# A change to a kernel

A Trainium2 kernel in Tile. Each change is traced through the code before it is run; then its result is given, and at the end why.

## The inputs

From the reference program:

~~~python
D_MODEL = 1024
BATCH = 1
SEQ = 1024
DEPTH = 2
N_EVEN = (DEPTH + 1) // 2
N_ODD = DEPTH // 2
SSD_HEADS = 16
SSD_HEAD_DIM = 64
SSD_INNER = SSD_HEADS * SSD_HEAD_DIM
SSD_GROUPS = 4
SSD_STATE = 128
SSD_CONV = 4
SSD_CONV_PAD = (2, 1)
SSD_CHUNK = 128
SSD_XBC = SSD_INNER + 2 * SSD_GROUPS * SSD_STATE
SC_WIDTH = 1024
SC_CONV = 3
MLA_HEADS = 8
MLA_Q_RANK = 256
MLA_KV_RANK = 128
MLA_NOPE = 64
MLA_ROPE = 32
MLA_V = 64
MLA_WIDTH = MLA_HEADS * MLA_V
ROPE_THETA = 10000.0
ATTN_BLOCK = 128
ATTN_SCALE = (MLA_NOPE + MLA_ROPE) ** -0.5
POOL_WINDOWS = (2, 4, 8, 16)
POOL_GROUP = 128
POOL_WIDTH = POOL_GROUP * len(POOL_WINDOWS)
EPS = 1e-5
ALPHA = (2 * DEPTH) ** 0.25
BETA = (8 * DEPTH) ** -0.25
EVEN_SIZES = (SSD_INNER, SSD_XBC, 2 * SSD_HEADS, SC_WIDTH, SC_WIDTH, SC_WIDTH, SC_WIDTH)
ODD_SIZES = (MLA_Q_RANK, MLA_KV_RANK, MLA_ROPE, MLA_WIDTH, POOL_WIDTH, POOL_WIDTH)
EVEN_PROJ = sum(EVEN_SIZES)
ODD_PROJ = sum(ODD_SIZES)
EVEN_OUT = SSD_INNER + SC_WIDTH
~~~

The reference program's inputs, by name, type and shape:

~~~text
x: float32 [1, 1024, 1024]
positions: int32 [1, 1024]
ev_w_in: float32 [1, 1024, 7200]
ev_conv_w: float32 [1, 4, 2048]
ev_conv_b: float32 [1, 2048]
ev_a_log: float32 [1, 2, 16]
ev_dt_bias: float32 [1, 2, 16]
ev_d_skip: float32 [1, 2, 16]
ev_norm_g: float32 [1, 1024]
ev_sc_conv_w: float32 [1, 3, 1024]
ev_w_out: float32 [1, 2048, 1024]
ev_ln_g: float32 [1, 1024]
ev_ln_b: float32 [1, 1024]
od_w_in: float32 [1, 1024, 1952]
od_q_norm_g: float32 [1, 256]
od_w_uq: float32 [1, 256, 768]
od_kv_norm_g: float32 [1, 128]
od_w_ukv: float32 [1, 128, 1024]
od_pool_w: float32 [1, 4, 128, 128]
od_pool_scale: float32 [1, 512]
od_w_out: float32 [1, 1024, 1024]
od_ln_g: float32 [1, 1024]
od_ln_b: float32 [1, 1024]
~~~

## The kernel

This version passes the check below. Parts that the changes do not touch are left out, as marked.

~~~python
from contextlib import ExitStack
import numpy as np
import concourse.bass as bass
import concourse.tile as tile
from concourse import mybir
from concourse._compat import with_exitstack
F32 = mybir.dt.float32
F32R = mybir.dt.float32r
I32 = mybir.dt.int32
AF = mybir.ActivationFunctionType
ALU = mybir.AluOpType
AX = mybir.AxisListType
PSUM = bass.MemoryType.PSUM
DRAM = bass.MemoryType.DRAM
P = 128
S = 1024
D = 1024
KD = D // P
HALF = 512
NB = S // P
G = 4
HPG = 4
HD = 64
ALPHA = float(np.float32(4 ** 0.25))
EPS = 1e-5
ATT_SCALE = float(np.float32(96 ** -0.5))
POOL_W = (2, 4, 8, 16)
def col_range(key):
    kd = key[0]
    if kd == "X":
        return 1024 + 128 * key[1]
    if kd == "B":
        return 2048 + 128 * key[1]
    if kd == "C":
        return 2560 + 128 * key[1]
    if kd == "br":
        return 3104 + 1024 * key[1] + 128 * key[2]
    raise KeyError(key)
def wtile(inputs, key):
    kd = key[0]
    w0 = np.asarray(inputs["ev_w_in"])[0]
    if kd == "Z":
        t = w0[512 * key[2]:512 * key[2] + 512, 256 * key[1]:256 * key[1] + 256]
        return t.reshape(4, P, 256).transpose(1, 0, 2).reshape(P, 1024)
    if kd == "O":
        return np.asarray(inputs["ev_w_out"])[0][128 * key[1]:128 * key[1] + 128]
    if kd == "I":
        t = np.asarray(inputs["od_w_in"])[0][:, key[1]:key[1] + 128]
    else:
        c = col_range(key)
# ... lines 51 to 58 stand in the diff
ROPE_AT = (2, 2)
L1_ORDER = "t0 l2 t1 l3 t2 l4 t3 l5 m0 l6 m1 l7".split()
# ... lines 61 to 67 stand in the diff
    def tile_steps(key):
        return [("fm", key, kk) for kk in range(KD)]
    def to_front(keys):
        n = 0
        while n < len(queue) and queue[n][2] != 0:
            n += 1
        queue[n:n] = [s for key in keys for s in tile_steps(key)]
    def pull(n):
        for _ in range(min(n, len(queue))):
            ops.append(queue.pop(0))
    for key in (("B", 0), ("C", 0), ("X", 0), ("X", 1)):
        queue += tile_steps(key)
    ops.append(("dt",))
    pull(len(queue))
    for j in range(J0):
        for q in BR_ORDER:
            queue += tile_steps(("br", q, j))
    for g in range(G):
        ops.append(("z0", g))
        pull(FB)
        for i, c in enumerate(C2):
            ops.append(("p2", g, c))
            if g > 0:
                ops.append(("z", g, c))
            pull(F2)
            if (g, i) == ROPE_AT:
                ops.append(("rope",))
            if i > 0:
                ops.append(("p2s", g, C2[i - 1]))
        ops.append(("p2s", g, C2[-1]))
        ops.append(("p2b", g))
        if g + 1 < G:
            to_front([("X", 2 * g + 2), ("X", 2 * g + 3), ("B", g + 1), ("C", g + 1)])
        ops.append(("p3f", g, C3[0]))
        pull(FC)
        for i, c in enumerate(C3):
            if i + 1 < NB:
                ops.append(("p3f", g, C3[i + 1]))
            if g == G - 1 and i == 2:
                ops.append(("tp", 0))
            if g == G - 1 and i == NB - 1:
                ops.append(("tp", 1))
            pull(F3)
            ops.append(("p3b", g, c))
        while any(s[1][0] in ("B", "C", "X") for s in queue):
            pull(1)
    ops.append(("end",))
    ops.append(("tp", 2))
    pull(4)
    ops.append(("tp", 3))
    pull(4)
    ops += [("sw", 0, i) for i in range(SW_N)]
    pull(len(queue))
    ops.append(("sw", 1, 0))
    for n in range(NP):
        for i in range(7):
            ops.append(("sp", n, i))
            if n + 1 < NP and 0 < i + 1 < SW_N:
                ops.append(("sw", n + 1, i + 1))
        if n + 2 < NP:
            ops.append(("sw", n + 2, 0))
        if n in YA_P:
            ops.append(("ya", YA_P.index(n)))
    for c in range(len(YA_P), NB):
        ops.append(("ya", c))
    return ops
SW_N = 6
YA_P = (1, 2)
PAIRS = [p for j in range(J0, 8) for p in ((("br", 1, j), ("br", 2, j)), (("br", 3, j), ("br", 0, j)))]
NP = len(PAIRS)
ODD_ORDER = [c for j in range(4) for c in (928 + 128 * j, 1440 + 128 * j)] + [416 + 128 * j for j in range(4)]
def weight_seq():
    seq = []
    for op in main_plan():
        if op[0] == "z0" and op[1] > 0:
            seq += [("Z", op[1], 0), ("Z", op[1], 1)]
        elif op[0] == "fm" and op[2] == 0:
            seq.append(op[1])
    seq += [("O", kk) for h in range(2) for kk in range(2 * KD)]
    seq += [("I", c) for c in ODD_ORDER]
    return seq
def weight_index():
    idx = {}
    for key in weight_seq() + [("Z", 0, 0), ("Z", 0, 1)] + [key for p in PAIRS for key in p]:
        idx.setdefault(key, len(idx))
    return idx
V_CONVW, V_CONVB, V_SCW, V_NG, V_QG, V_KVG, V_PS, V_N = 0, 64, 80, 104, 112, 114, 115, 119
def pack(inputs):
    f = lambda n: np.asarray(inputs[n])
    x = f("x")[0]
    w = f("ev_w_in")[0]
    w1 = f("od_w_in")[0]
    tiles = [wtile(inputs, key) for key in weight_index()]
    vec = np.zeros((P, V_N), x.dtype)
    cw = f("ev_conv_w")[0]
    vec[:, V_CONVW:V_CONVW + 64] = cw.reshape(4, 16, P).transpose(2, 1, 0).reshape(P, 64)
    vec[:, V_CONVB:V_CONVB + 16] = f("ev_conv_b")[0].reshape(16, P).T
# ... lines 165 to 210 left out
class Weights:
# ... lines 212 to 217 left out
    def load(self, upto):
        while self.loaded < min(upto, self.limit):
            i = self.loaded
            raw = self.pool.tile([P, 1024], F32, name="wraw", tag="wraw", bufs=RAWB)
# ... lines 222 to 224 left out
    def split(self, upto):
        nc = self.k.nc
        while self.done < min(upto, self.limit):
            i = self.done
            self.load(i + 1)
            raw = self.raw.pop(i)
            hi = self.pool.tile([P, 1024], F32R, name="whi", tag="whi", bufs=3)
# ... lines 232 to 241 left out
    def get(self, key):
# ... lines 243 to 246 left out
        return self.out.pop(i)
class K:
    pass
def setup(k):
# ... lines 251 to 253 left out
    k.dram = ctx.enter_context(tc.tile_pool(name="dr", bufs=1, space=DRAM))
# ... lines 255 to 266 left out
    k.pb = ctx.enter_context(tc.tile_pool(name="psb", bufs=4, space=PSUM))
def big(k, name):
    return k.big.tile([P, 4096], F32R, name=name, tag="big")
def view(t, n):
    return t.rearrange("p (a b) -> p a b", a=n)
def cody(v, bits):
    out, rest = [], v
    for b in bits:
        m, e = np.frexp(rest)
        q = np.round(m * 2.0 ** b) / 2.0 ** b * 2.0 ** int(e)
        out.append(float(q))
        rest -= q
    out.append(float(np.float32(rest)))
    return out
def rope_tables(k, tmp):
    nc, a = k.nc, k.a
    V = nc.vector
# ... lines 284 to 290 left out
    V.tensor_copy(out=posf, in_=posi)
    rest = t("ang")
    V.tensor_tensor(out=view(rest, NB), in0=bc_last(posf, 16), in1=bc_mid(invf, 1, NB), op=ALU.mult)
# ... lines 294 to 298 left out
        V.tensor_scalar(out=nn, in0=v, scalar1=float(1.0 / two_pi), scalar2=mag, op0=ALU.mult, op1=ALU.add)
        V.tensor_scalar(out=nn, in0=nn, scalar1=mag, scalar2=None, op0=ALU.subtract)
    nn = t("rnn")
    for i, sh in enumerate((18, 6, None)):
        if sh is not None:
# ... lines 304 to 309 left out
            for cc in cody(c - two_pi if c > np.pi else c, (9, 10)):
                q = t("rq")
                V.tensor_scalar(out=q, in0=top, scalar1=2.0 ** -sh, scalar2=cc, op0=ALU.mult, op1=ALU.mult)
                terms.append(q)
# ... lines 314 to 317 left out
        V.scalar_tensor_tensor(out=ph, in0=nn, scalar=-P1, in1=ph, op0=ALU.mult, op1=ALU.add)
# ... lines 319 to 330 left out
        V.scalar_tensor_tensor(out=acc, in0=nn, scalar=-pc, in1=acc, op0=ALU.mult, op1=ALU.add)
    lim = 3.1415925
    V.tensor_scalar(out=acc, in0=acc, scalar1=lim, scalar2=-lim, op0=ALU.min, op1=ALU.max)
    V.scalar_tensor_tensor(out=nn, in0=acc, scalar=-1.0, in1=acc, op0=ALU.mult, op1=ALU.max)
    V.tensor_scalar(out=nn, in0=nn, scalar1=-1.0, scalar2=float(np.float32(np.pi / 2)), op0=ALU.mult, op1=ALU.add)
    nc.scalar.activation(out=k.sin2[:, :, 16:32], in_=view(acc, NB), func=AF.Sin)
    nc.scalar.activation(out=k.cos2[:, :, 0:16], in_=view(nn, NB), func=AF.Sin)
    V.tensor_copy(out=k.cos2[:, :, 16:32], in_=k.cos2[:, :, 0:16])
    V.tensor_scalar(out=k.sin2[:, :, 0:16], in0=k.sin2[:, :, 16:32], scalar1=-1.0, scalar2=None, op0=ALU.mult)
# ... lines 340 to 351 left out
def dt_chain(k, tp, X):
    nc, a, sp = k.nc, k.a, k.dts_pool
    V = nc.vector
    alog = tp.tile([P, 32], F32, name="alog")
    nc.sync.dma_start(out=alog, in_=a["alog"].partition_broadcast(P))
    dsk = tp.tile([P, 32], F32, name="dsk")
    nc.sync.dma_start(out=dsk, in_=a["dsk"].partition_broadcast(P))
    k.dsum = sp.tile([P, 16], F32, name="dsum")
    V.tensor_tensor(out=k.dsum, in0=dsk[:, 0:16], in1=dsk[:, 16:32], op=ALU.add)
    aexp = tp.tile([P, 32], F32, name="aexp")
    nc.scalar.activation(out=aexp, in_=alog, func=AF.Exp)
    t = lambda nm: tp.tile([P, 256], F32, name=nm)
    e, s, s2, p = t("de"), t("dsv"), t("ds2"), t("dp")
    V.scalar_tensor_tensor(out=e, in0=X, scalar=-1.0, in1=X, op0=ALU.mult, op1=ALU.max)
    nc.scalar.activation(out=e, in_=e, func=AF.Exp, scale=-1.0)
    V.tensor_scalar(out=s, in0=e, scalar1=2.0, scalar2=None, op0=ALU.add)
    V.reciprocal(out=s, in_=s)
    V.tensor_tensor(out=s, in0=s, in1=e, op=ALU.mult)
    V.tensor_tensor(out=s2, in0=s, in1=s, op=ALU.mult)
    V.tensor_scalar(out=p, in0=s2, scalar1=1.0 / 17.0, scalar2=None, op0=ALU.mult)
    for j in range(7, 0, -1):
        V.scalar_tensor_tensor(out=p, in0=p, scalar=1.0 / (2 * j + 1), in1=s2, op0=ALU.add, op1=ALU.mult)
    V.scalar_tensor_tensor(out=p, in0=p, scalar=1.0, in1=s, op0=ALU.add, op1=ALU.mult)
    V.tensor_scalar(out=X, in0=X, scalar1=0.0, scalar2=None, op0=ALU.max)
    dt = k.dtk = sp.tile([P, 256], F32, name="dtk")
    V.scalar_tensor_tensor(out=dt, in0=p, scalar=2.0, in1=X, op0=ALU.mult, op1=ALU.add)
    da = t("da")
    V.scalar_tensor_tensor(out=view(da, NB), in0=view(dt, NB), scalar=-1.0, in1=bc_mid(aexp, 1, NB), op0=ALU.mult, op1=ALU.mult)
    ones = tp.tile([P, P], F32, name="ones")
# ... lines 381 to 387 left out
    k.cs = sp.tile([P, 256], F32, name="cs")
    k.dw = sp.tile([P, 256], F32, name="dw")
    k.ecs = sp.tile([P, 256], F32, name="ecs")
    k.etot = sp.tile([P, 256], F32, name="etot")
    k.eb = sp.tile([P, 256], F32, name="eb")
# ... lines 393 to 396 left out
    V.tensor_tensor(out=dec, in0=cp[:, 256:512], in1=k.cs, op=ALU.subtract)
    nc.scalar.activation(out=dec, in_=dec, func=AF.Exp)
    V.tensor_scalar(out=dt, in0=dt, scalar1=0.25, scalar2=None, op0=ALU.mult)
    V.tensor_tensor(out=k.dw, in0=dec, in1=dt, op=ALU.mult)
    V.tensor_scalar(out=e, in0=dt, scalar1=1e-37, scalar2=None, op0=ALU.max)
    nc.scalar.activation(out=e, in_=e, func=AF.Ln)
    V.tensor_tensor(out=k.eb, in0=e, in1=k.cs, op=ALU.subtract)
    k.ed = sp.tile([P, P], F32, name="ed")
    V.tensor_tensor(out=view(k.ed, NB), in0=view(k.eb, NB)[:, :, 16:32], in1=view(k.eb, NB)[:, :, 0:16], op=ALU.subtract)
# ... lines 406 to 420 left out
def layer0_main(k):
    nc, tc, a = k.nc, k.tc, k.a
    V, A, GP, PE = nc.vector, nc.scalar, nc.gpsimd, nc.tensor
    W = k.W
    k.x1d = k.dram.tile([NB, P, D], F32, name="x1d")
    k.yad = k.dram.tile([NB, P, D], F32, name="yad")
# ... lines 427 to 429 left out
    k.dts_pool = sctx.enter_context(tc.tile_pool(name="dts", bufs=1))
# ... lines 431 to 435 left out
    def xhl(h, kk):
        t = xs[h][kk // 4]
        return t[:, 0, kk % 4, :], t[:, 1, kk % 4, :]
    zdh, zdl = (dtp.tile([P, KD, 288], F32R, name=f"zd{x}") for x in "hl")
    zps = []
    for c in range(NB):
        if c < 4:
            if c % 2 == 0:
                zp = k.pa.tile([P, 1024], F32, name="zdp", tag="pa")
            zps.append(zp[:, HALF * (c % 2):HALF * (c % 2) + 288])
        else:
            zps.append(k.pb.tile([P, 512], F32, name="zdp", tag="pb")[:, 0:288])
        if c % 2 == 1 and c < 4:
            zps.append(view(zp, 2)[:, :, 0:288])
    zpair, zps = [zps[2], zps[5]], zps[0:2] + zps[3:5] + zps[6:]
    for kk in range(KD):
        if kk % 4 == 0:
            zr = view(dtp.tile([P, 1024], F32, name="zraw", tag="zraw", bufs=1), 4)
            zsrc = a["wt"][W.idx["Z", 0, kk // 4]].rearrange("p (k f) -> p k f", k=4)
            nc.sync.dma_start(out=zr[:, 0:1], in_=zsrc[:, 0:1])
        raw = view(W.pool.tile([P, 1024], F32, name="xraw", tag="wraw", bufs=RAWB), 2)
        if kk == 0:
            nc.sync.dma_start(out=raw[:, 0, :], in_=a["xT"][0, :, kk, :])
            nc.sync.dma_start(out=wdt, in_=a["wdt"].rearrange("p k f -> p (k f)"))
            nc.sync.dma_start(out=raw[:, 1, :], in_=a["xT"][1, :, kk, :])
        else:
            nc.sync.dma_start(out=raw, in_=a["xT"][:, :, kk, :].rearrange("h p t -> p h t"))
        if kk % 4 == 0:
            nc.sync.dma_start(out=zr[:, 1:4], in_=zsrc[:, 1:4])
        split(nc, zdh[:, kk, 0:256], zdl[:, kk, 0:256], zr[:, kk % 4], V)
        for h in range(2):
            split(nc, *xhl(h, kk), raw[:, h, :], V)
            if kk + h == 0:
                split(nc, zdh[:, :, 256:288], zdl[:, :, 256:288], view(wdt, KD), V)
        if kk == 1:
            k.load_consts()
        if kk == 5:
            W.load(1)
        for c in range(NB):
            o = (c % 4) * P
            mm3(nc, zps[c], *(t[:, o:o + P] for t in xhl(c // 4, kk)), zdh[:, kk, :], zdl[:, kk, :], kk == 0, kk == KD - 1)
    W.split(1)
    k.cos2 = k.const.tile([P, NB, 32], F32, name="cos2")
    k.sin2 = k.const.tile([P, NB, 32], F32, name="sin2")
    tp = eb4 = dw4 = ecs4 = et4 = dt4 = ed4 = None
    def op_dt():
        nonlocal tp, eb4, dw4, ecs4, et4, dt4, ed4
        st = groups[0]
        zx = big(k, "zx").bitcast(F32)
        st["zs"], st["xtm"] = view(zx[:, 0:2048], NB), view(zx[:, 2048:4096], NB)
        X = dtp.tile([P, 256], F32, name="dx")
        dtb = dtp.tile([P, 32], F32, name="dtb")
        nc.sync.dma_start(out=dtb, in_=a["dtb"].partition_broadcast(P))
        for c, n, p in [(0, 2, zpair[0]), (2, 2, zpair[1])] + [(c, 1, zps[c].unsqueeze(1)) for c in range(4, NB)]:
            V.tensor_tensor(out=view(X, NB)[:, c:c + n], in0=p[:, :, 256:288], in1=bc_mid(dtb, 1, n), op=ALU.add)
            zt = view(cv("zt")[:, 0:256 * n], n)
            A.activation(out=zt, in_=p[:, :, 0:256], func=AF.Tanh, scale=0.5)
            V.scalar_tensor_tensor(out=st["zs"][:, c:c + n], in0=zt, scalar=1.0, in1=p[:, :, 0:256], op0=ALU.add, op1=ALU.mult)
        dt_chain(k, dtp, X)
        dctx.close()
        tp = sctx.enter_context(tc.tile_pool(name="ssdt", bufs=1))
        eb4, dw4, ecs4, et4, dt4 = (t.rearrange("p (c d h) -> p c d h", c=NB, d=2) for t in (k.eb, k.dw, k.ecs, k.etot, k.dtk))
        ed4 = view(k.ed, NB)
    def t4(name):
        return cvp.tile([P, S], F32, name=name, tag="t4", bufs=T4B)
    def t2(name, dt=F32):
        return tp.tile([P, 512], dt, name=name, tag="t2", bufs=T2B)
# ... lines 503 to 509 stand in the diff
        lo = HALF * h
        acc = cv("cacc")
        A.activation(out=acc, in_=ps[:, lo:lo + HALF], func=AF.Identity, bias=k.vec[:, V_CONVB + idx:V_CONVB + idx + 1], scale=w(2))
        for j, sh in ((1, -1), (0, -2), (3, 1)):
            a0 = -sh if h == 0 and sh < 0 else 0
            a1 = HALF - sh if h == 1 and sh > 0 else HALF
            V.scalar_tensor_tensor(out=acc[:, a0:a1], in0=ps[:, lo + a0 + sh:lo + a1 + sh], scalar=w(j), in1=acc[:, a0:a1], op0=ALU.mult, op1=ALU.add)
        th = cv("cth")
        A.activation(out=th, in_=acc, func=AF.Tanh, scale=0.5)
        if dst is None:
            dst = acc
        V.scalar_tensor_tensor(out=dst, in0=th, scalar=1.0, in1=acc, op0=ALU.add, op1=ALU.mult)
        return dst
    br = {}
    def br_conv(u, j):
        hs = [slice(0, HALF), slice(HALF, S)]
        w = lambda i: k.vec[:, V_SCW + 3 * j + i:V_SCW + 3 * j + i + 1]
        br["a"] = []
        for h in range(2):
            acc = cvp.tile([P, 512], F32, name="bra", tag="bra", bufs=2)
            A.mul(out=acc, in_=u[:, hs[h]], mul=w(1))
            for i, sh in ((0, -1), (2, 1)):
                a0 = 1 if h == 0 and sh < 0 else 0
                a1 = HALF - 1 if h == 1 and sh > 0 else HALF
                lo = HALF * h + sh
                V.scalar_tensor_tensor(out=acc[:, a0:a1], in0=u[:, lo + a0:lo + a1], scalar=w(i), in1=acc[:, a0:a1], op0=ALU.mult, op1=ALU.add)
            br["a"].append(acc)
    def fm_finish(key, ps):
        kd = key[0]
        if kd == "X":
            g, j = key[1] // 2, key[1] % 2
            st = groups[g]
            if j == 0 and "xfm" not in st:
                st["xfm"] = view(big(k, "xfm").bitcast(F32), 4)
            for h in range(2):
                conv_half(ps, key[1], st["xfm"][:, j, HALF * h:HALF * h + HALF], h)
        elif kd in ("B", "C"):
            g, q = key[1], "BC".index(kd)
            st = groups[g]
            if "xfm" not in st:
                st["xfm"] = view(big(k, "xfm").bitcast(F32), 4)
            for h in range(2):
                conv_half(ps, 8 + 4 * q + g, st["xfm"][:, 2 + q, HALF * h:HALF * h + HALF], h)
        else:
            q, j = key[1], key[2]
            hs = [slice(0, HALF), slice(HALF, S)]
            if q == 1:
                br["u"] = t4("bru")
                A.copy(out=br["u"], in_=ps)
            elif q == 2:
                u = br["u"]
                V.tensor_tensor(out=u, in0=ps, in1=u, op=ALU.mult)
                br_conv(u, j)
            elif q == 0:
                for h in range(2):
                    V.tensor_tensor(out=br["a"][h], in0=ps[:, hs[h]], in1=br["a"][h], op=ALU.mult)
            else:
                for h in range(2):
                    th = cv("brt")
                    A.activation(out=th, in_=ps[:, hs[h]], func=AF.Tanh, scale=0.5)
                    V.scalar_tensor_tensor(out=th, in0=th, scalar=1.0, in1=ps[:, hs[h]], op0=ALU.add, op1=ALU.mult)
                    acc = br["a"][h]
                    GP.tensor_tensor(out=acc, in0=acc, in1=th, op=ALU.mult)
                    nc.sync.dma_start(out=k.ybd[j, :, hs[h]], in_=acc)
    live = {}
    def op_fm(key, kk):
        if kk == 0:
            live[key] = (W.get(key), k.pa.tile([P, 1024], F32, name="gps", tag="pa"))
        (whi, wlo), ps = live[key]
# ... lines 579 to 583 left out
    def op_z0(g):
        st = groups[g]
        if g > 0:
            st["zw"] = (W.get(("Z", g, 0)), W.get(("Z", g, 1)))
            zx = big(k, "zx").bitcast(F32)
            st["zs"], st["xtm"] = view(zx[:, 0:2048], NB), view(zx[:, 2048:4096], NB)
# ... lines 590 to 592 left out
    def op_z(g, c):
        st = groups[g]
        h, o = c // 4, (c % 4) * P
        ps = k.pb.tile([P, 512], F32, name="zps", tag="pb")[:, 0:256]
        for kk in range(KD):
            wh, wl = st["zw"][kk // 4]
            mm3(nc, ps, *(t[:, o:o + P] for t in xhl(h, kk)), view(wh, 4)[:, kk % 4, :], view(wl, 4)[:, kk % 4, :], kk == 0, kk == KD - 1)
        zt = t1("zt")
        A.activation(out=zt, in_=ps, func=AF.Tanh, scale=0.5)
        V.scalar_tensor_tensor(out=st["zs"][:, c, :], in0=zt, scalar=1.0, in1=ps, op0=ALU.add, op1=ALU.mult)
# ... lines 603 to 608 left out
    def op_p2(g, c):
        st = groups[g]
# ... lines 611 to 615 left out
        A.copy(out=st["xtm"][:, c, :], in_=ps[:, 0:256])
        bhl = t1("bhl", F32R)
        bh, bl = bhl[:, 0:P], bhl[:, P:256]
        split(nc, bh, bl, ps[:, 256:384], V)
        xd = t2("xd")
# ... lines 621 to 624 left out
        xh, xl = t2("xdh", F32R), t2("xdl", F32R)
        split(nc, xh[:, cols], xl[:, cols], xd[:, cols], nc.gpsimd)
        st["s", c] = (bh, bl, xh[:, cols], xl[:, cols])
    def op_p2s(g, c):
        st = groups[g]
        g4 = slice(4 * g, 4 * g + 4)
        hin = st["hin"]
        bh, bl, xh, xl = st.pop(("s", c))
        sps = k.pb.tile([P, 512], F32, name="sps", tag="pb")
        mm3(nc, sps[:, s_cols(c)], bh, bl, xh, xl, True, True)
        for d in range(2):
# ... lines 636 to 640 left out
                V.tensor_tensor(out=dst, in0=src, in1=h_decay(g, c, d), op=ALU.add)
                st["seen", d].add(c)
            elif c == (0, NB - 1)[d]:
                A.copy(out=dst, in_=src)
                st["seen", d].add(c)
            else:
                A.copy(out=dst, in_=src)
                st["late", d].append(c)
    def h_decay(g, c, d):
        o = 256 * d
        hm = t1("hm")
        GP.tensor_tensor(out=view(hm, HPG), in0=view(groups[g]["hin"][:, c, o:o + 256], HPG), in1=bc_last(et4[:, c, d, 4 * g:4 * g + 4], HD), op=ALU.mult)
        return hm
    def op_p2b(g):
        st = groups[g]
        hin = st["hin"]
        late = [sorted(st["late", 0]), sorted(st["late", 1], reverse=True)]
        while any(late):
            for d in (1, 0):
                if late[d]:
                    c = late[d].pop(0)
                    dst = hin[:, c + 1 - 2 * d, 256 * d:256 * d + 256]
                    V.tensor_tensor(out=dst, in0=dst, in1=h_decay(g, c, d), op=ALU.add)
    def op_p3f(g, c):
        st = groups[g]
        g4 = slice(4 * g, 4 * g + 4)
        blk = slice(P * c, P * c + P)
        cbp = k.pb.tile([P, 512], F32, name="cbp", tag="pb")
        cb, later = cbp[:, 0:P], cbp[:, P:2 * P]
        PE.matmul(cb, st["xfm"][:, 2, blk], st["xfm"][:, 3, blk], start=True, stop=True)
        E2 = tp.tile([P, 2, 512], F32, name="E2", tag="E2", bufs=E2B)
        hs = slice(512 * g, 512 * g + 512)
        nc.sync.dma_start(out=E2, in_=k.crow[c:c + 1, :, hs].partition_broadcast(P))
        E4 = E2.rearrange("p d (h l) -> p d h l", h=HPG)
        E = E4[:, 0]
        with tc.issue_after(st["xd", C2[E_AT]]):
            for h in range(HPG):
                A.activation(out=E4[:, 1, h], in_=E4[:, 1, h], func=AF.Identity, bias=ed4[:, c, 4 * g + h:4 * g + h + 1])
            A.copy(out=later, in_=k.mask)
            V.copy_predicated(out=E, mask=bc_mid(later.bitcast(I32), 1, HPG), data=E4[:, 1])
        for h in range(HPG):
            A.activation(out=E[:, h], in_=E[:, h], func=AF.Exp, bias=eb4[:, c, 0, 4 * g + h:4 * g + h + 1])
        cd = tp.tile([P, 8], F32, name="cd", tag="cd", bufs=3)
        junk = tp.tile([P, P], F32, name="junk", tag="junk", bufs=1)
        V.scalar_tensor_tensor(out=junk, in0=cb, scalar=1.0, in1=k.ident, op0=ALU.mult, op1=ALU.mult, accum_out=cd[:, 4:5])
        V.scalar_tensor_tensor(out=cd[:, 0:4], in0=dt4[:, c, 1, g4], scalar=cd[:, 4:5], in1=k.dsum[:, g4], op0=ALU.mult, op1=ALU.add)
        V.tensor_tensor(out=E, in0=E, in1=bc_mid(cb, 1, HPG), op=ALU.mult)
        st["cd", c] = cd[:, 0:4]
        E = E2[:, 0]
        st["f", c] = E
    def op_p3b(g, c):
        st = groups[g]
        M = st.pop(("f", c))
        g4 = slice(4 * g, 4 * g + 4)
        blk = slice(P * c, P * c + P)
        xt = st["xtm"][:, c, :]
        yo = k.pb.tile([P, 512], F32, name="yo", tag="pb")
        cols = h_cols(c)
        d = dirs(cols)
        PE.matmul(yo[:, cols], st["xfm"][:, 3, blk], st["hin"][:, c, cols], start=True, stop=True)
        to = t2("to")
        tov, yov = (t.rearrange("p (d h e) -> p d h e", d=2, h=HPG)[:, d] for t in (to, yo))
        V.tensor_tensor(out=tov, in0=yov, in1=bc_last(ecs4[:, c, d, g4], HD), op=ALU.mult)
        yd = k.pb.tile([P, 512], F32, name="yd", tag="pb")[:, 0:256]
        for h in range(HPG):
            PE.matmul(yd[:, HD * h:HD * h + HD], M[:, P * h:P * h + P], xt[:, HD * h:HD * h + HD], start=True, stop=True)
        ta = t1("ta")
        GP.tensor_tensor(out=view(ta, HPG), in0=view(xt, HPG), in1=bc_last(st.pop(("cd", c)), HD), op=ALU.mult)
# ... lines 709 to 718 stand in the diff
        V.tensor_scalar(out=r, in0=r, scalar1=1.0 / (16 * 1024), scalar2=EPS, op0=ALU.mult, op1=ALU.add)
        GP.tensor_tensor(out=r, in0=r, in1=k.neghalf.broadcast_to([P, NB]), op=ALU.pow)
        V.tensor_scalar(out=r, in0=r, scalar1=0.25, scalar2=None, op0=ALU.mult)
        rp = k.pb.tile([P, 512], F32, name="rinvp", tag="pb")
        PE.transpose(out=rp[:NB, 0:P], in_=r, identity=k.ident)
        rt = k.const.tile([NB, P], F32, name="rinvt")
        A.copy(out=rt, in_=rp[:NB, 0:P])
        rd = k.dram.tile([NB, P], F32, name="rinvd")
        nc.sync.dma_start(out=rd, in_=rt)
        sctx.close()
        k.w2 = bctx.enter_context(tc.tile_pool(name="w2", bufs=1))
        k.rrow = k.w2.tile([P, S], F32, name="rrow")
        nc.sync.dma_start(out=k.rrow, in_=rd.rearrange("c t -> (c t)").unsqueeze(0).partition_broadcast(P))
    T = {}
    def op_tp(kk):
        ra, rb = (W.pool.tile([P, 1024], F32, name="xtraw", tag="wraw", bufs=RAWB) for _ in range(2))
        for r, q in ((ra, kk), (rb, kk + 4)):
            nc.sync.dma_start(out=view(r, 2), in_=a["xT"][:, :, q, :].rearrange("h p t -> p h t"))
        a0, a1, b0, b1 = ra[:, 0:HALF], ra[:, HALF:S], rb[:, 0:HALF], rb[:, HALF:S]
        for o, p, q in ((a0, a1, a0), (a1, b1, a1), (b1, b1, a0), (b0, b0, b1)):
            V.tensor_tensor(out=o, in0=p, in1=q, op=ALU.subtract)
        t = big(k, "xT4").rearrange("p (s a t) -> p s a t", s=2, a=4)
        for i, r in ((0, ra), (2, rb)):
            split(nc, t[:, 0, i:i + 2, :], t[:, 1, i:i + 2, :], view(r, 2), V)
        T[kk] = t
    sp = [dict() for _ in PAIRS]
    def op_sw(n, i):
        st = sp[n]
        if i == 0:
            st["r"] = []
            for key in PAIRS[n]:
                r = W.pool.tile([P, 1024], F32, name="sraw", tag="wraw", bufs=RAWB)
                nc.sync.dma_start(out=r, in_=a["wt"][W.idx[key]])
                st["r"].append(r)
            return
        r1, r2 = st["r"]
        h1, h2 = halves(r1), halves(r2)
        def wsplit(pool, tags, r):
            hi, lo = (pool.tile([P, 1024], F32R, name=t, tag=t, bufs=b) for t, b in tags)
            split(nc, hi, lo, r, V)
            return list(zip(halves(hi), halves(lo)))
        if i == 1:
            st["L11"], st["L12"] = wsplit(W.pool, (("whi", 3), ("wlo", 3)), r1)
        elif i == 2:
            t = k.w2.tile([P, HALF], F32, name="s3t", tag="s3t", bufs=1)
            GP.tensor_tensor(out=t, in0=h1[0], in1=h2[0], op=ALU.subtract)
            s3 = k.w2.tile([P, 2, HALF], F32R, name="s3", tag="s3", bufs=2)
            split(nc, s3[:, 0], s3[:, 1], t, V)
            st["S3"] = (s3[:, 0], s3[:, 1])
        elif i == 3:
            GP.tensor_tensor(out=h2[0], in0=h2[0], in1=h2[1], op=ALU.add)
            st["S1"], st["L22"] = wsplit(W.pool, (("whi", 3), ("wlo", 3)), r2)
        elif i == 4:
            V.tensor_tensor(out=h1[0], in0=h2[0], in1=h1[0], op=ALU.subtract)
            V.tensor_tensor(out=h1[1], in0=h1[1], in1=h1[0], op=ALU.subtract)
        else:
            st["S2"], st["S4"] = wsplit(k.w2, (("b4h", 2), ("b4l", 2)), r1)
    def snap(ps):
        t = k.w2.tile([P, HALF], F32, name="snap", tag="snap", bufs=3)
        A.copy(out=t, in_=ps)
        return t
    def comb(out, ps, t):
        V.tensor_tensor(out=out, in0=ps, in1=t, op=ALU.add)
    def silu2(h, src):
        th = cv("brt")
        A.activation(out=th, in_=src, func=AF.Tanh, scale=0.5)
        V.scalar_tensor_tensor(out=th, in0=th, scalar=1.0, in1=src, op0=ALU.add, op1=ALU.mult)
        br["th", h] = th
    def gate(h, j):
        acc = br["a"][h]
        GP.tensor_tensor(out=acc, in0=acc, in1=br.pop(("th", h)), op=ALU.mult)
        nc.sync.dma_start(out=k.ybd[j, :, HALF * h:HALF * h + HALF], in_=acc)
    PRODS = (("L11", 0, "A"), ("L12", 1, "B"), ("S2", "T2", "A"), ("S3", "T3", "D"), ("S1", "T1", "A"), ("L22", "T4", "D"), ("S4", 3, "A"))
    TI = {"T1": 0, "T3": 1, "T4": 2, "T2": 3}
    def op_sp(n, i):
        st = sp[n]
        left, right, bank = PRODS[i]
        if bank not in st:
            st[bank] = k.pb.tile([P, 512], F32, name="s" + bank, tag="pb")
            fresh = True
        else:
            fresh = False
        ps = st[bank]
        wh, wl = (view(t, 4) for t in st.pop(left))
        for kk in range(4):
            if right in TI:
                mh, ml = T[kk][:, 0, TI[right], :], T[kk][:, 1, TI[right], :]
            else:
                mh, ml = xhl(right // 2, 4 * (right % 2) + kk)
            for m, (s_, x_) in enumerate(((wh, mh), (wh, ml), (wl, mh))):
                PE.matmul(ps, s_[:, kk, :], x_, start=fresh and kk == 0 and m == 0, stop=kk == 3 and m == 2, skip_group_check=True)
        first, j = PAIRS[n][0][1] == 1, PAIRS[n][0][2]
        lo, hi = slice(0, HALF), slice(HALF, S)
        if i == 0:
            st["p1"] = snap(ps)
            if first:
                br["u"] = t4("bru")
        elif i == 1:
            c = br["u"][:, lo] if first else cv("c11")
            comb(c, ps, st.pop("p1"))
            if not first:
                silu2(0, c)
        elif i == 2:
            st["v"] = snap(ps)
        elif i == 3:
            st["d7"] = snap(ps)
        elif i == 4:
            if first:
                comb(br["u"][:, hi], ps, st.pop("d7"))
            else:
                c = cv("c22")
                comb(c, ps, st.pop("d7"))
                GP.tensor_tensor(out=br["a"][1], in0=c, in1=br["a"][1], op=ALU.mult)
        elif i == 5:
            c = cv("c21")
            comb(c, ps, st.pop("v"))
            if first:
                GP.tensor_tensor(out=br["u"][:, lo], in0=c, in1=br["u"][:, lo], op=ALU.mult)
            else:
                GP.tensor_tensor(out=br["a"][0], in0=c, in1=br["a"][0], op=ALU.mult)
                gate(0, j)
        elif first:
            V.tensor_tensor(out=br["u"][:, hi], in0=ps, in1=br["u"][:, hi], op=ALU.mult)
            br_conv(br["u"], j)
        else:
            silu2(1, ps)
            gate(1, j)
        if n == NP - 1 and i == 0:
            W.release()
    k.ay = {}
    def op_ya(c):
        if c // 2 not in k.ay:
            k.ay[c // 2] = big(k, f"ay{c // 2}").rearrange("p (s a t) -> p s a t", s=2, a=KD)
        o = (c % 2) * P
        t = k.ay[c // 2]
        y = W.pool.tile([P, S], F32, name="yab", tag="wraw", bufs=RAWB)
        nc.sync.dma_start(out=y, in_=k.yad[c])
        ps = k.pa.tile([P, 1024], F32, name="yat", tag="pa")
        for f in range(KD):
            PE.transpose(out=ps[:, P * f:P * f + P], in_=y[:, P * f:P * f + P], identity=k.ident)
        V.tensor_tensor(out=view(y, KD), in0=view(ps, KD), in1=bc_mid(k.rrow[:, P * c:P * c + P], 1, KD), op=ALU.mult)
        split(nc, t[:, 0, :, o:o + P], t[:, 1, :, o:o + P], view(y, KD), V)
    table = {"fm": op_fm, "z0": op_z0, "z": op_z, "p2": op_p2, "p2s": op_p2s, "p2b": op_p2b, "p3f": op_p3f, "p3b": op_p3b, "dt": op_dt, "rope": lambda: rope_tables(k, t2), "end": op_end, "ya": op_ya, "tp": op_tp, "sw": op_sw, "sp": op_sp}
    for op in main_plan():
        table[op[0]](*op[1:])
    bctx.close()
def row_add(k, xr, ps):
    for n in range(2):
        sl = slice(HALF * n, HALF * n + HALF)
        k.nc.vector.scalar_tensor_tensor(out=xr[:, sl], in0=xr[:, sl], scalar=ALPHA, in1=ps[n], op0=ALU.mult, op1=ALU.add)
def row_stats(k, pool, xr, ps=None):
    nc = k.nc
    V = nc.vector
    st6 = pool.tile([P, 2, 6], F32, name="st6", tag="st6", bufs=2)
    for n in range(2):
        sl = slice(HALF * n, HALF * n + HALF)
        if ps is not None:
            V.scalar_tensor_tensor(out=xr[:, sl], in0=xr[:, sl], scalar=ALPHA, in1=ps[n], op0=ALU.mult, op1=ALU.add)
        V.bn_stats(out=st6[:, n, :], in_=xr[:, sl])
    mv = pool.tile([P, 2], F32, name="mv", tag="mv", bufs=2)
    V.bn_aggr(out=mv, in_=st6)
    rs = pool.tile([P, 1], F32, name="rs", tag="rs", bufs=2)
    V.tensor_scalar(out=rs, in0=mv[:, 1:2], scalar1=EPS, scalar2=None, op0=ALU.add)
    nc.gpsimd.tensor_tensor(out=rs, in0=rs, in1=k.neghalf, op=ALU.pow)
    return mv[:, 0:1], rs
def outproj0(k):
    nc, tc, a = k.nc, k.tc, k.a
    V, A, GP, PE = nc.vector, nc.scalar, nc.gpsimd, nc.tensor
    W = k.W
    octx = ExitStack()
    pool = octx.enter_context(tc.tile_pool(name="op0", bufs=1))
    lng = pool.tile([P, D], F32, name="lng")
    lnb = pool.tile([P, D], F32, name="lnb")
    t4 = lambda nm: pool.tile([P, D], F32, name=nm, tag="t4", bufs=8)
    by = {}
    def yhl(kk, c):
        if kk < KD:
            t, o = k.ay[c // 2], (c % 2) * P
            return t[:, 0, kk, o:o + P], t[:, 1, kk, o:o + P]
        t, o = by[c // 4, (kk - KD) // 4], (c % 4) * P
        return t[:, 0, kk % 4, o:o + P], t[:, 1, kk % 4, o:o + P]
    def yb_load(j):
        raw = W.pool.tile([P, D], F32, name="ybr", tag="wraw", bufs=RAWB)
        nc.sync.dma_start(out=raw, in_=k.ybd[j])
        for h in range(2):
            if (h, j // 4) not in by:
                by[h, j // 4] = big(k, f"by{h}{j // 4}").rearrange("p (s a t) -> p s a t", s=2, a=4)
            t = by[h, j // 4]
            split(nc, t[:, 0, j % 4, :], t[:, 1, j % 4, :], raw[:, HALF * h:HALF * h + HALF], V, scale=0.5)
    k.x1hi, k.x1lo = [None, None], [None, None]
    def ln_rows(c, xr):
        mean, rs = row_stats(k, pool, xr)
        nm = pool.tile([P, 1], F32, name="nm0", tag="nm0", bufs=2)
        V.tensor_scalar(out=nm, in0=mean, scalar1=-1.0, scalar2=None, op0=ALU.mult)
        A.activation(out=xr, in_=xr, func=AF.Identity, bias=nm)
        A.mul(out=xr, in_=xr, mul=rs)
        GP.tensor_tensor(out=xr, in0=xr, in1=lng, op=ALU.mult)
        GP.tensor_tensor(out=xr, in0=xr, in1=lnb, op=ALU.add)
        nc.sync.dma_start(out=k.x1d[c], in_=xr)
    def ln_t(c, xn):
        h, o = c // 4, (c % 4) * P
        if k.x1hi[h] is None:
            k.x1hi[h] = view(big(k, f"x1hi{h}"), KD)
            k.x1lo[h] = view(big(k, f"x1lo{h}"), KD)
        ps = k.pa.tile([P, 1024], F32, name="lnt2", tag="pa")
        for f in range(KD):
            PE.transpose(out=ps[:, P * f:P * f + P], in_=xn[:, P * f:P * f + P], identity=k.ident)
        split(nc, k.x1hi[h][:, :, o:o + P], k.x1lo[h][:, :, o:o + P], view(ps, KD), V)
    rows = {}
    for h in range(2):
        ps = []
        for c in range(4):
            if c < 2:
                t = k.pa.tile([P, 1024], F32, name="ops", tag="pa")
                ps.append([t[:, 0:HALF], t[:, HALF:D]])
            else:
                ps.append([k.pb.tile([P, 512], F32, name="ops", tag="pb") for _ in range(2)])
        def gemm(kk, c, w):
            mm6(nc, ps[c], *yhl(kk, 4 * h + c), halves(w[0]), halves(w[1]), kk == 0, kk == 2 * KD - 1)
        for kk in range(2 * KD - 2):
            w = W.get(("O", kk))
            for c in range(4):
                gemm(kk, c, w)
            if h == 0 and kk in YB_AT:
                yb_load(YB_AT.index(kk))
            with tc.issue_after(W.last):
                if h == 0 and kk == KD + 3:
                    nc.sync.dma_start(out=lng, in_=a["ln"][0:1, :].partition_broadcast(P))
                    nc.sync.dma_start(out=lnb, in_=a["ln"][1:2, :].partition_broadcast(P))
                if kk in X_AT:
                    c = 4 * h + X_AT.index(kk)
                    rows[c] = t4("h0")
                    nc.sync.dma_start(out=rows[c], in_=a["x"][c])
            if h == 1 and kk == KD:
                tok = layer1_in(k)
        w = [W.get(("O", kk)) for kk in (2 * KD - 2, 2 * KD - 1)]
        for c in range(4):
            for q in range(2):
                gemm(2 * KD - 2 + q, c, w[q])
            if h == 1 and c >= 2:
                ln_t(c - 2, rows[c - 2])
            row_add(k, rows[4 * h + c], ps[c])
        for c in range(4 * h, 4 * h + 4):
            ln_rows(c, rows[c])
    layer1_fm(k, tok, lambda c: ln_t(c, rows[c]), octx.close)
def layer1_in(k):
    nc, tc, a = k.nc, k.tc, k.a
    V, A, GP, PE = nc.vector, nc.scalar, nc.gpsimd, nc.tensor
    W = k.W
    pool = k.ctx.enter_context(tc.tile_pool(name="l1a", bufs=1, side="right"))
    w1h = view(big(k, "w1h")[:, 0:KD * 416], KD)
    w1l = view(big(k, "w1l")[:, 0:KD * 416], KD)
    for q in range(4):
        raw = W.pool.tile([P, 1024], F32, name="w1raw", tag="wraw", bufs=RAWB)
        rv = view(raw[:, 0:832], 2)
        nc.sync.dma_start(out=rv, in_=a["w1t"][:, 2 * q:2 * q + 2, :])
        split(nc, w1h[:, 2 * q:2 * q + 2, :], w1l[:, 2 * q:2 * q + 2, :], rv, V)
    k.krt = pool.tile([P, NB, 32], F32, name="krt")
    st = {}
    def tok(c):
        if "qkt" not in st:
            st["qkt"] = view(big(k, "qkt").bitcast(F32)[:, 0:NB * 384], NB)
            k.qkt = st["qkt"]
        h, o = c // 4, (c % 4) * P
        ps = k.pb.tile([P, 512], F32, name="tps", tag="pb")
        for kk in range(KD):
            mm3(nc, ps[:, 0:416], k.x1hi[h][:, kk, o:o + P], k.x1lo[h][:, kk, o:o + P], w1h[:, kk, :], w1l[:, kk, :], kk == 0, kk == KD - 1)
        ss = pool.tile([P, 2], F32, name="ss2", tag="ss2", bufs=2)
        A.activation(out=k.qkt[:, c, 0:256], in_=ps[:, 0:256], func=AF.Square, accum_out=ss[:, 0:1])
        A.activation(out=k.qkt[:, c, 256:384], in_=ps[:, 256:384], func=AF.Square, accum_out=ss[:, 1:2])
        V.tensor_scalar(out=ss[:, 0:1], in0=ss[:, 0:1], scalar1=1.0 / 256, scalar2=EPS, op0=ALU.mult, op1=ALU.add)
        V.tensor_scalar(out=ss[:, 1:2], in0=ss[:, 1:2], scalar1=1.0 / 128, scalar2=EPS, op0=ALU.mult, op1=ALU.add)
        GP.tensor_tensor(out=ss, in0=ss, in1=k.neghalf.broadcast_to([P, 2]), op=ALU.pow)
        V.tensor_scalar(out=k.qkt[:, c, 0:256], in0=ps[:, 0:256], scalar1=ss[:, 0:1], scalar2=None, op0=ALU.mult)
        V.tensor_scalar(out=k.qkt[:, c, 256:384], in0=ps[:, 256:384], scalar1=ss[:, 1:2], scalar2=None, op0=ALU.mult)
        m1 = pool.tile([P, 2, 32], F32, name="m1", tag="m1", bufs=2)
        V.tensor_tensor(out=m1[:, 0, :], in0=ps[:, 384:416], in1=k.cos2[:, c, :], op=ALU.mult)
        V.tensor_tensor(out=m1[:, 1, 0:16], in0=ps[:, 400:416], in1=k.sin2[:, c, 0:16], op=ALU.mult)
        V.tensor_tensor(out=m1[:, 1, 16:32], in0=ps[:, 384:400], in1=k.sin2[:, c, 16:32], op=ALU.mult)
        V.tensor_tensor(out=k.krt[:, c, :], in0=m1[:, 0, :], in1=m1[:, 1, :], op=ALU.add)
    return tok
def layer1_fm(k, tok, ln_t, close0):
    nc, tc, a = k.nc, k.tc, k.a
    V, A, GP, PE = nc.vector, nc.scalar, nc.gpsimd, nc.tensor
    W = k.W
    wts, parts_ps = {}, {}
    tiles = [("I", c) for c in ODD_ORDER]
    def mmh(i, h):
        if i not in wts:
            wts[i] = W.get(tiles[i])
        whi, wlo = wts[i]
        wh, wl = view(whi, KD), view(wlo, KD)
        ps = k.pb.tile([P, 512], F32, name="fps", tag="pb")
        for kk in range(KD):
            mm3(nc, ps, wh[:, kk, :], wl[:, kk, :], k.x1hi[h][:, kk, :], k.x1lo[h][:, kk, :], kk == 0, kk == KD - 1)
        parts_ps[i, h] = ps
# ... lines 1015 to 1026 left out
    pwr = W.pool.tile([P, 1024], F32, name="pwr", tag="wraw", bufs=RAWB)[:, 0:512]
# ... lines 1028 to 1030 left out
    split(nc, pwh, pwl, pwr, GP)
    for c in range(4, NB):
        tok(c)
    k.zs = view(big(k, "zsc").bitcast(F32), 4)
# ... lines 1035 to 1037 left out
    def evac(i, h):
        ps = parts_ps.pop((i, h))
        sl = slice(HALF * h, HALF * h + HALF)
        if i < 8 and i % 2 == 0:
            gi = i // 2
            if gi not in ups:
                ups[gi] = pool.tile([P, UP], F32, name="upad", tag="upad", bufs=2)
                GP.memset(ups[gi][:, 0:8], 0.0)
                GP.memset(ups[gi][:, UP - 8:UP], 0.0)
            A.copy(out=ups[gi][:, 8 + HALF * h:8 + HALF * h + HALF], in_=ps)
# ... lines 1048 to 1053 left out
        else:
            dst = k.zs[:, i - 8, sl]
        A.activation(out=dst, in_=ps, func=AF.Tanh, scale=0.5)
        V.scalar_tensor_tensor(out=dst, in0=dst, scalar=1.0, in1=ps, op0=ALU.add, op1=ALU.mult)
    def pool_chain(gi):
# ... lines 1059 to 1062 left out
        for lev in range(nlev):
            nx = pool.tile([P, UP], F32, name="psum", tag="psums", bufs=2)
            if lev == 0:
                nlo, nhi = lo + 1, hi
                GP.tensor_tensor(out=nx[:, nlo:nhi], in0=cur[:, nlo - 1:nhi - 1], in1=cur[:, nlo:nhi], op=ALU.add)
            else:
                nlo, nhi = lo + sh, hi - sh
                GP.tensor_tensor(out=nx[:, nlo:nhi], in0=cur[:, nlo - sh:nhi - sh], in1=cur[:, nlo + sh:nhi + sh], op=ALU.add)
# ... lines 1071 to 1073 left out
        V.scalar_tensor_tensor(out=pf, in0=cur[:, 8:8 + S], scalar=1.0 / POOL_W[gi], in1=u[:, 8:8 + S], op0=ALU.mult, op1=ALU.subtract)
# ... lines 1075 to 1081 left out
    def pool_mm(gi):
        ph, pl = pool_in.pop(gi)
# ... lines 1084 to 1106 left out
def layer1_wu(k):
    nc, tc, a = k.nc, k.tc, k.a
    GP = nc.gpsimd
# ... lines 1110 to 1116 left out
    for q in range(2):
        raw = k.W.pool.tile([P, 1024], F32, name="uqraw", tag="wraw", bufs=RAWB)
        nc.sync.dma_start(out=raw[:, 0:768], in_=a["wuq"][:, q, :])
        split(nc, uqh[:, q, :], uql[:, q, :], raw[:, 0:768], GP)
    raw = k.W.pool.tile([P, 1024], F32, name="ukraw", tag="wraw", bufs=RAWB)
    nc.sync.dma_start(out=raw[:, 0:512], in_=a["wuk"])
    nc.sync.dma_start(out=raw[:, 512:1024], in_=a["wuv"])
    split(nc, k.ukh, k.ukl, raw[:, 0:512], GP)
    split(nc, uvh, uvl, raw[:, 512:1024], GP)
    k.wctx.close()
    return uqh, uql, uvh, uvl
def layer1_up(k, pool, wu, krope, knope):
    nc = k.nc
    V, A, PE = nc.vector, nc.scalar, nc.tensor
# ... lines 1131 to 1135 left out
    def front(c):
# ... lines 1137 to 1142 left out
        for j in range(3):
            g = k.vec[:, V_QG + j:V_QG + j + 1]
            dh, dl = (cqh[:, P * j:P * j + P], cql[:, P * j:P * j + P]) if j < 2 else (k.ckh[:, o:o + P], k.ckl[:, o:o + P])
            A.mul(out=dh, in_=ps[:, P * j:P * j + P], mul=g)
            V.scalar_tensor_tensor(out=dl, in0=ps[:, P * j:P * j + P], scalar=g, in1=dh.bitcast(F32), op0=ALU.mult, op1=ALU.subtract)
        return cqh, cql
    def back(c, cqh, cql):
# ... lines 1150 to 1156 left out
        A.copy(out=dst[:, :, :, 0:64], in_=qv[:, :, :, 0:64])
# ... lines 1158 to 1160 left out
        V.tensor_tensor(out=m1, in0=qv[:, :, :, 64:96], in1=cb, op=ALU.mult)
# ... lines 1162 to 1164 left out
        V.tensor_tensor(out=dst[:, :, :, 64:96], in0=m1, in1=m2, op=ALU.add)
# ... lines 1166 to 1184 left out
def attention(k):
    nc, tc, a = k.nc, k.tc, k.a
    V, A, GP, PE = nc.vector, nc.scalar, nc.gpsimd, nc.tensor
# ... lines 1188 to 1192 left out
    GP.memset(krp[:, :, 0:64], 0.0)
    V.tensor_copy(out=krp[:, :, 64:96], in_=k.krt)
# ... lines 1195 to 1220 left out
    def scores(hd, i):
# ... lines 1222 to 1228 left out
        V.tensor_reduce(out=nm, in_=ps, axis=AX.X, op=ALU.max)
        V.tensor_scalar(out=nm, in0=nm, scalar1=-ATT_SCALE, scalar2=None, op0=ALU.mult)
        pt = pool.tile([P, S], F32, name="pt", tag="pt", bufs=3)
        sm = pool.tile([P, 1], F32, name="sm", tag="sm", bufs=3)
        A.activation(out=pt, in_=ps, func=AF.Exp, bias=nm, scale=ATT_SCALE, accum_out=sm)
        V.reciprocal(out=sm, in_=sm)
        GP.tensor_scalar(out=pt, in0=pt, scalar1=sm, scalar2=1.0, op0=ALU.mult, op1=ALU.mult)
# ... lines 1236 to 1249 left out
    def pv(hd, q, part):
# ... lines 1251 to 1263 left out
        if part == 1:
            po = 64 * (hd % 2)
            t = pool.tile([P, 512], F32, name="yt", tag="yt", bufs=2)[po:po + 64]
            A.copy(out=t[:, 0:256], in_=y[64:128, o:o + 256])
            A.copy(out=t[:, 256:512], in_=y[0:64, o:o + 256])
            GP.tensor_tensor(out=t[:, 0:256], in0=t[:, 256:512], in1=t[:, 0:256], op=ALU.add)
            z = k.zs[po:po + 64, hd // 2, 256 * q:256 * q + 256]
            GP.tensor_tensor(out=z, in0=z, in1=t[:, 0:256], op=ALU.mult)
# ... lines 1272 to 1277 left out
    for n, (hd, i) in enumerate(work):
        if i == PI and hd + 1 < 8:
# ... lines 1280 to 1282 left out
            if hd + 1 == 7:
                op1 = OutProj1(k)
                for _ in range(WOB):
# ... lines 1286 to 1289 left out
        if vproj:
            vproj.pop(0)()
            if n == 0:
                while vproj:
                    vproj.pop(0)()
        if n + LA < len(work):
            pts[n + LA] = scores(*work[n + LA])
        trans(hd, i, pts.pop(n))
        if pvq:
            pv(*pvq.pop(0))
# ... lines 1300 to 1302 left out
    while pvq:
        pv(*pvq.pop(0))
# ... lines 1305 to 1308 left out
class OutProj1:
# ... lines 1310 to 1317 left out
    def load(self):
        k = self.k
        sq = self.next.pop(0)
        raw = self.pool.tile([P, D], F32, name="woraw", tag="woraw", bufs=WOB)
        k.nc.sync.dma_start(out=raw, in_=k.a["wo1"][:, 4 * sq[0] + sq[1], :])
        self.raws.append((sq, raw))
    def split(self):
        k = self.k
        (s, q), raw = self.raws.pop(0)
# ... lines 1327 to 1330 left out
    def part(self, c, s):
# ... lines 1332 to 1334 left out
        src = k.yd if s == 1 else k.zs
        split(nc, y[:, 0], y[:, 1], src[:, :, blk], nc.vector, scale=0.5)
        if s == 1:
# ... lines 1338 to 1340 left out
            else:
                self.ps[c] = [k.pb.tile([P, 512], F32, name="o1ps", tag="pb") for _ in range(2)]
# ... lines 1343 to 1348 left out
    def run(self, out):
        k, nc, tc, a = self.k, self.k.nc, self.k.tc, self.k.a
        V, GP = nc.vector, nc.gpsimd
        with tc.tile_pool(name="op1", bufs=1) as pool:
# ... lines 1353 to 1361 left out
            for c in range(NB):
# ... lines 1363 to 1368 left out
                ps = self.ps.pop(c)
                hs = [slice(0, HALF), slice(HALF, D)]
                mean, rs = row_stats(k, pool, xr, ps)
                xn = pool.tile([P, D], F32, name="xn", tag="t4", bufs=3)
# ... lines 1373 to 1382 left out
    k.W = Weights(k, k.wctx.enter_context(tc.tile_pool(name="w0", bufs=2)))
# ... lines 1384 to 1392 left out
def kernel(**inputs):
# ... lines 1394 to 1398 left out
    for name in NAMES:
        arr = np.ascontiguousarray(arrays[name])
        feeds[f"in_{name}_dram"] = arr
        args.append(nc.dram_tensor(f"in_{name}_dram", arr.shape, mybir.dt.from_np(arr.dtype), kind="ExternalInput").ap())
    args.append(nc.dram_tensor("out_0_dram", (S, D), F32, kind="ExternalOutput").ap())
# ... lines 1404 to 1407 left out
~~~

## The check

Each version is built for the chip and then run in the instruction-level simulator with its race detector on. The run must end, and the outputs must be finite and agree with the reference within bounds. A version can fail by a data race, a semaphore race, a deadlock, NaN or inf, wrong values, a read of memory that it has not written, or a refusal by the build. The simulator fills memory that was never written with NaN and refuses most reads of bytes that still belong to an earlier tile. Tile gives a tile its slot at its first write; tiles of one tag take their slots in the order in which the code first writes them, while other ready work may be reordered; a deadlock over slots is found when the kernel is built.

## Change 1, to the kernel above

~~~diff
--- before.py
+++ after.py
@@ -51,8 +51,8 @@
         t = w0[:, c:c + 128]
     return t.reshape(KD, P, P).transpose(1, 0, 2).reshape(P, 1024)
 BR_ORDER = (1, 2, 0, 3)
-F2, F3, FB, FC = 0, 6, 4, 0
-J0 = 4
+F2, F3, FB, FC = 0, 5, 4, 0
+J0 = 3
 C2 = (0, 7, 1, 6, 2, 5, 3, 4)
 C3 = (3, 4, 5, 2, 6, 1, 7, 0)
 E_AT = 5
@@ -61,7 +61,7 @@
 YB_AT = (0, 1, 2, 3, 4, 5, 6, 7)
 X_AT = (10, 11, 12, 13)
 WOB, WOI, WOG, PI, NV, LA = 2, 3, 1, 1, 0, 2
-T4B, T2B, CVB, RAWB, E2B = 1, 6, 3, 3, 4
+T1B, T4B, T2B, CVB, RAWB, E2B = 4, 1, 5, 3, 3, 4
 def main_plan():
     ops = []
     queue = []
@@ -503,7 +503,7 @@
     def cv(name):
         return cvp.tile([P, 512], F32, name=name, tag="cv", bufs=CVB)
     def t1(name, dt=F32):
-        return tp.tile([P, 256], dt, name=name, tag="t1", bufs=4)
+        return tp.tile([P, 256], dt, name=name, tag="t1", bufs=T1B)
     groups = [dict() for _ in range(G)]
     def conv_half(ps, idx, dst, h):
         w = lambda j: k.vec[:, V_CONVW + 4 * idx + j:V_CONVW + 4 * idx + j + 1]
@@ -709,10 +709,10 @@
         for q in range(d.start, d.stop):
             GP.tensor_tensor(out=ta, in0=to[:, 256 * q:256 * q + 256], in1=ta, op=ALU.add)
         V.tensor_tensor(out=ta, in0=yd, in1=ta, op=ALU.add)
-        yg = t1("yg")
-        GP.tensor_tensor(out=yg, in0=ta, in1=st["zs"][:, c, :], op=ALU.mult)
+        yg = tp.tile([P, 256], F32, name="yg", tag="yg", bufs=2)
+        V.tensor_tensor(out=yg, in0=ta, in1=st["zs"][:, c, :], op=ALU.mult)
         A.activation(out=ta, in_=yg, func=AF.Square, accum_out=k.ssq[:, c, g:g + 1])
-        nc.sync.dma_start(out=k.yad[c, :, 256 * g:256 * g + 256], in_=yg)
+        A.dma_start(out=k.yad[c, :, 256 * g:256 * g + 256], in_=yg)
     def op_end():
         r = k.const.tile([P, NB], F32, name="rinv")
         V.tensor_reduce(out=r, in_=k.ssq, axis=AX.X, op=ALU.add)
~~~

### Trace

1. The diff in order.
   - `F3` 6→5 and `J0` 4→3 alter `main_plan`, `PAIRS`, `NP`, `weight_seq` and `weight_index`. Through these they touch tags "whi"/"wlo", "wraw", "pa", "t4", "bra" and "big".
   - `T2B` 6→5 takes one [P,512] F32 slot from tag "t2". `T1B = 4` is a new name.
   - `t1` now says `bufs=T1B`, the same value 4.
   - `yg` leaves tag "t1" for its own tag "yg" with 2 slots of [P,256] F32. The multiply moves from GP to V, and the store to `k.yad` moves from the SP queue to the ACT queue.

2. Are all four branch quarters of every `j` still computed once? `for j in range(J0)` queues j = 0..2: 12 tiles of 8 steps, 96 steps. `PAIRS` takes `range(J0, 8)`: j = 3..7, two pairs each, so `NP` = 10. Together these cover j = 0..7. `ybd[j]` is written by `fm_finish` for j < 3 and by `gate` for j ≥ 3, so `yb_load(j)` finds all eight rows. Closed.

3. Are the weights found under the right index? `weight_index` goes through `weight_seq()`, the two Z keys of group 0, then `key for p in PAIRS for key in p`. The `br` keys of j = 3 leave the sequence and come in through `PAIRS`; `op_sw` reads `a["wt"][W.idx[key]]`, and `pack` builds `tiles` from the same index. The body of `load` and the origin of `limit` are left out. In the printed lines nothing is a literal count of 4 branches.

4. The queue by hand, with `FB` = 4 and `F3` = 5, counting branch steps consumed.
   - g=0: `z0`, pull 4 → 4. `to_front` skips the 4 remaining steps of br(1,0), then inserts 32. Eight trips pull 40 = 4 + 32 + 4, so 12 are consumed and br(2,0) is half done.
   - g=1: pull 4 → 16, a boundary. 32 are inserted at the front; 40 pulls = 32 + 8 → 24.
   - g=2: pull 4 → 28, half of br(3,0). 40 pulls = 4 + 32 + 4 → 36.
   - g=3: pull 4 → 40. Nothing is inserted; 40 pulls → 80.
   - After `end`: 4, 4, and then `pull(len(queue))` takes the last 8 → 96.
   The `B`, `C` and `X` tiles of group g+1 are done inside the loop each time, before `p2(g+1, ...)` needs `xfm`. The trailing `while` has nothing to do.

5. Do three "whi" slots still suffice at `z0`, where `W.get` takes two Z tiles? At g=1 br(2,0) is half done: 1 + 2 = 3. The pull of 4 finishes it and no new tile begins. At g=2 the count 24 is a boundary; Z takes 2 and br(3,0) opens: 3. At g=3, 36 is half a tile, then 40 closes it: 3. The old numbers were 20, 40, 60 before each `z0`, with the same phases (half, boundary, half). Three slots hold, and the weight order follows the plan because `weight_seq` walks `main_plan()`.

6. Can the `tp` operations, which take two of three "wraw" slots, now lock against the branch weights? `tp 0` comes in g=3 before trip i=2, at 50 consumed (tile 6 open). `tp 1` comes at 75 (tile 9 open, begun at 72). `tp 2` comes at 80, a boundary, with two tiles left. The old values were 76, 106 and 112: an open tile, an open tile begun in trip 6, a boundary, with 16 steps left in both. A weight's `wraw` is freed by its split, which needs a "whi" slot, which a finished `fm` frees. No `fm` reads `T`, so no cycle appears.

7. Does the state `br` cross into the Strassen phase correctly? The last main tiles are br(0,2) and br(3,2). These consume `br["a"]` and store it. `op_sp(0, 0)` then takes a new `t4("bru")` at T4B = 1; the old one's last readers are in `br_conv` of j = 2, earlier in code. `op_sp` 5 and 6 of odd pairs use `br["a"]` made by `br_conv` in the pair before. Pair 0 is first again (`PAIRS[n][0][1] == 1`). `YA_P` (1, 2) lies inside 10, and `W.release()` fires at n = 9. Two more pairs use the same seven-product scheme on data already covered by eight pairs; the arithmetic per product is unchanged, so no bound is threatened by anything printed.

8. Tag "t2" at 5 slots, in the steady loop. `op_p2` takes `xd`, `xdh`, `xdl`; the pair of the chunk before lives until its `p2s`. At p2(c1), before p2s(c0): 2 + 3 = 5. At the next trip p2s(c0) has freed two. `op_p3b` takes one `to`. Five are enough, and even a shortage would only delay, because `p2s` takes no "t2" tile.

9. Tag "t2" in `rope_tables`, called with `t2` at (2, 2). Two pairs (chunks 7 and 1) are live there, 4 slots. Does rope wait for ever on them? `p2s` of chunk 7 reads `xh, xl` and takes "pb" only, so it may go ahead while rope waits. `p2s` of chunk 1 stands after `p2(2, 6)` but likewise needs no "t2" slot; `bhl` of chunk 6 is written from PSUM, not from `xd`. So the four slots come free. What remains is rope's own demand: `rest`, `nn`, `top`, the `q` terms, `acc`. The definition of `t` and the folding of `terms` are left out. Each value is 128 columns wide, so several may share a [P,512] tile or each may take one. Whether at most five are live at once stays open, the one place where a slot deadlock could hide.

10. Space. "t2" gives back 512 × 4 = 2048 bytes per partition; "yg" takes 2 × 256 × 4 = 2048. Both are in pool `tp`. The sum is unchanged.

11. `yg` itself. `tp` is set by `op_dt` before any `p3b`, and the closure reads it. `V.tensor_tensor` has `ta` and `st["zs"]` in SBUF, both over 128 partitions from partition 0, so the start quadrants agree and no quadrant hang arises. V's previous instruction writes `ta`, which this one reads; the Trainium skill's VectorE page says the drain does not make such a read safe, but Tile tracks the access and emits the wait. `A.activation(out=ta, in_=yg)` overwrites `ta` after V reads it, again a tracked cross-engine pair. A third `yg` waits for the first tile's Square and store; neither needs a later `yg`. Tag "t1" loses a tenant and keeps four slots.

12. `A.dma_start` to `k.yad`. The Trainium skill's DMA page lists ACT as an HWDGE issuer, and this is a plain F32 copy, with no cast or accumulate. That page also warns that two DMAs are unordered without a completion wait. The reader is `nc.sync.dma_start(out=y, in_=k.yad[c])` in `op_ya`, now behind another queue. `k.yad` is a tile of `k.dram`, so its writes are in the tracked history and the read waits on the stores' semaphores. Each store covers its own `c` and 256 columns, so stores do not overlap. Closed by `k.yad = k.dram.tile(...)`.

13. Weighing. Queue phases, weight slots, coverage of `j`, space and operand legality all hold. The riskiest new access is the ACT store of `yad`, closed by its being a tracked DRAM tile. The only open point is rope's live set against five slots; if it failed, the build would report a deadlock. The balanced budget and matching phases rest on printed lines, and no printed line shows a sixth live tile. The forecast is a pass, with deadlock as the remaining risk.

Verdict before the run: it passes the check (chance of passing: 79 in 100).

### Result

The version deadlocked.

~~~text
DeadlockException: Deadlock detected!
Tile E2_3499 (needed by I-3500, InstDMACopy from kernel.py::673) is waiting for a slot of tag 'E2' (without tag= or offset=, a tile's tag is its name) of pool 'ssdt' (bufs=4); all of that tag's slots are held by E2_3238, E2_3257, E2_3341, E2_3408.
Tile rq_2926 (needed by I-2927, InstTensorScalarPtr from kernel.py::312) is waiting for a slot of tag 't2' of pool 'ssdt' (bufs=5); all of that tag's slots are held by ang_2900, racc_2902, rnn_2903, rq_2924, rtop_2921.
Tile whi_3880 (needed by I-3882, InstTensorCopy from kernel.py::416) is waiting for a slot of tag 'whi' (without tag= or offset=, a tile's tag is its name) of pool 'w0' (bufs=3); all of that tag's slots are held by whi_2627, whi_2718, whi_3832.
Tile wraw_4373 (needed by I-4374, InstDMACopy from kernel.py::222) is waiting for a slot of tag 'wraw' (without tag= or offset=, a tile's tag is its name) of pool 'w0' (bufs=3); all of that tag's slots are held by wraw_3836, wraw_3884, wraw_3890.
If the tiles on a line above must be live at the same time, raise bufs= for their tag or give some of them another tag.
  line 1404, in kernel: with tile.TileContext(nc, schedule_with_timeline_sim=True) as tc:
~~~

## Trying a fix

Step 9 left the fatal count open. Line 2 of the message settles it: ang_2900, racc_2902, rnn_2903, rtop_2921 and rq_2924 fill all five "t2" slots, and rq_2926 at line 312 needs a sixth. `T2B` 6→5 set this off. Every holder is a rope tile, so the chunk pairs had already freed theirs. The E2, whi and wraw lines likely report work queued behind rope and the later `p2` tiles. Rope needs a sixth place without more space. `nn` and `acc` are read by the final Sin activations, so both likely hold their tiles from here to the end. Rope views 128 columns; "yg" has two idle slots of 256 columns during `p2` of group 2. Putting both there keeps `T2B` at 5; restoring 6 would add 2048 bytes per partition.

~~~diff
--- before.py
+++ after.py
@@ -501,4 +501,8 @@
     def t2(name, dt=F32):
         return tp.tile([P, 512], dt, name=name, tag="t2", bufs=T2B)
+    def rope_tile(name, dt=F32):
+        if name in ("racc", "rnn"):
+            return tp.tile([P, 256], dt, name=name, tag="yg", bufs=2)
+        return t2(name, dt)
     def cv(name):
         return cvp.tile([P, 512], F32, name=name, tag="cv", bufs=CVB)
@@ -859,5 +863,5 @@
         V.tensor_tensor(out=view(y, KD), in0=view(ps, KD), in1=bc_mid(k.rrow[:, P * c:P * c + P], 1, KD), op=ALU.mult)
         split(nc, t[:, 0, :, o:o + P], t[:, 1, :, o:o + P], view(y, KD), V)
-    table = {"fm": op_fm, "z0": op_z0, "z": op_z, "p2": op_p2, "p2s": op_p2s, "p2b": op_p2b, "p3f": op_p3f, "p3b": op_p3b, "dt": op_dt, "rope": lambda: rope_tables(k, t2), "end": op_end, "ya": op_ya, "tp": op_tp, "sw": op_sw, "sp": op_sp}
+    table = {"fm": op_fm, "z0": op_z0, "z": op_z, "p2": op_p2, "p2s": op_p2s, "p2b": op_p2b, "p3f": op_p3f, "p3b": op_p3b, "dt": op_dt, "rope": lambda: rope_tables(k, rope_tile), "end": op_end, "ya": op_ya, "tp": op_tp, "sw": op_sw, "sp": op_sp}
     for op in main_plan():
         table[op[0]](*op[1:])
~~~

Six "t2" slots sufficed before. With two long-lived tiles moved, at most four of rope's remain there at its former peak, against five slots. Group 1's `yg` tiles drain without rope, and group 2's come after it, so "yg" forms no cycle. Space is unchanged. The risks are left-out rope lines that allocate these names again or slice past 256 columns, and a second deadlock in "E2", "whi" or "wraw" hidden by this one. A pass is likely. Chance of passing: 84 in 100.

The patched version passed the check.

The run confirms that the build finds no deadlock over slots and the check passes; the patched version was not run on a chip. It cures the fault and keeps `T2B` at 5. That "racc" and "rnn" reach the allocator by name, fit 256 columns and live to the end was a guess at left-out lines. It gives up some freedom: group 2's first two `yg` tiles must each wait until rope releases a slot.

## Why change 1 failed

The rule comes from the message: all tiles of a tag that must be live at the same time have to fit its `bufs`. Waiting helps only when some holder can finish without the tile that waits.

Here none could, likely because `terms.append(q)` keeps each multiple for a folding whose lines are left out. Before the change `T2B` = 6 gave rope just the place it lacked.

On a chip there is nothing to observe, because the build ends before a program exists.

On a chip. The build stops while the instructions are being ordered, so no program exists and nothing reaches a chip.

The trace in hindsight. Step 9 stopped short. It said "Whether at most five are live at once stays open" and called the definition of `t` and the folding of `terms` left out; step 13 then leaned on "no printed line shows a sixth live tile". The printed lines nearly count it: `rest = t("ang")`, `nn = t("rnn")`, a `top` read by each `q`, an `acc` read with `nn` afterwards, and a `cody(..., (9, 10))` loop of three passes (`cody` returns one value per entry of `bits` and then the remainder) that appends each `q`. With one tile per call, those four and the first two `q` tiles are six, exactly the old `T2B`; how the third `q` finds a slot is not printed.

Step 8's "even a shortage would only delay" holds for the `p2` pairs of which it speaks; it does not carry over to rope, whose own tiles held all five slots while it asked for a sixth. Step 9 was right that the `xdh`/`xdl` slots come free. The patched version shows that step 10's exact space trade could stand: the new "yg" tag had room for two of rope's tiles at that point of the plan.

To carry over. When `bufs` of a shared tag is lowered, count the tiles live at once in every user of that tag, including a helper that receives the allocator as an argument and keeps tiles in a list such as `terms`.
